# Two-layer differential attention and retention network with final RMS normalisation

A Trainium2 kernel in Tile, and a series of changes to it. Each change is traced through the code, then its result is given.

The kernel records its work as `Plan` operations with read and write lists, and `issue` later emits them in an order that `arrange` picks among those the recorded edges allow. Projections run as seven block products per `Unit` on the tensor engine, each operand split into a high and a low part, with `hi_of` on ACT and `lo_of` on DVE. SBUF is reused by tag: `view` caches one tile per tag and index, `place` makes a fresh one-slot tile under the same tag, and `Buf` records who holds which range. A claim of a range adds every recorded user of its previous holder as a predecessor, and later use of that holder fails an assertion. The retention phase walks 16 blocks of four tiles, paying off queued output products through `fill` while partial sums accumulate in DRAM by `dma_add`.

## The inputs

The reference program's inputs, by name, type and shape:

~~~text
x_prompt: float32 [1, 512, 1024]
x_sample: float32 [1, 512, 1024]
norm_g: float32 [2, 1024]
da_w_in: float32 [1, 1024, 8192]
da_lambda_q1: float32 [1, 128]
da_lambda_k1: float32 [1, 128]
da_lambda_q2: float32 [1, 128]
da_lambda_k2: float32 [1, 128]
da_subln_g: float32 [1, 256]
da_w_out: float32 [1, 2048, 1024]
ret_w_in: float32 [1, 1024, 6144]
ret_decay_fwd: float32 [1, 8]
ret_decay_bwd: float32 [1, 8]
ret_subln_g: float32 [1, 256]
ret_w_out: float32 [1, 2048, 1024]
final_norm_g: float32 [1024]
~~~

## The kernel

This version passes the check below. Parts that the changes do not touch are left out, as marked.

~~~python
import itertools
import math
from contextlib import ExitStack
import concourse.bass as bass
import concourse.tile as tile
from concourse import mybir
from concourse._compat import with_exitstack
F32 = mybir.dt.float32
F32R = mybir.dt.float32r
AF = mybir.ActivationFunctionType
ALU = mybir.AluOpType
AX = mybir.AxisListType
P = 128
S = 512
D = 1024
KT = D // P
NT = S // P
NH = 8
NG = 2
DI = 2048
SC = P ** -0.5
EPS = 1e-6
SUB_EPS = 1e-5
LAMBDA_INIT = 0.8 - 0.6 * math.exp(-0.3 * 0)
MAN = [mybir.EngineType.PE, mybir.EngineType.DVE, mybir.EngineType.Activation, mybir.EngineType.Pool,
       mybir.EngineType.SP]
ENGINES = ("PE", "ACT", "DVE", "POOL", "SP")
PASSES = ((0, 0), (0, 1), (1, 0))
WS_BUFS = 7
LAG = 4
B_OF = dict(P1="B11", P2="B21", P5="T1", P6="T2", P3="B22", P7="T3", P4="T4")
B_SLOT = dict(B11=0, B21=4, T1=8, T2=12, B22=16, T3=20, T4=24)
BANK_OF = dict(P1="x", P6="x", P7="x", P4="x", P5="z", P3="z", P2="y")
OPENS = ("P1", "P5", "P2")
SEQ = ("P1", "P2", "P5", "P6", "P3", "P7", "P4")
class Buf:
    def __init__(self, plan, tag, bufs, make, at=None):
        self.tag, self.make, self.tile = tag, make, None
        self.ring = plan.rings.setdefault(tag, [])
        self.nth = len(self.ring)
        self.ring.append(self)
        self.bufs = bufs
        self.users, self.first = [], None
        self.at = at(self.nth % bufs) if at else None
        self.taken = False
    @property
    def t(self):
        if self.tile is None:
            self.tile = self.make(self.nth % self.bufs)
        return self.tile
    def __getitem__(self, at):
        return self.t[at]
class Plan:
    WINDOW = 24
    AFTER = dict(PE=0.2, DVE=0.12, ACT=0.13, POOL=0.13, SP=0.0)
    BUS = 380.0
    AHEAD = 15.0
    def __init__(self):
        self.rings, self.state, self.ops, self.places = {}, {}, [], []
    def op(self, eng, cost, fn, r=(), w=(), lands=0.0, kb=0, load=False):
        n = len(self.ops)
        costs = eng if isinstance(eng, dict) else {eng: cost}
        preds, order = set(), set()
        for keys, writes in ((r, False), (w, True)):
            keys = [key if isinstance(key, tuple) else (key, None) for key in keys]
            for thing, part in keys:
                parts = self.state.setdefault(id(thing), {"thing": thing})
                if isinstance(thing, Buf):
                    if thing.nth + thing.bufs < len(thing.ring):
                        late = thing.ring[thing.nth + thing.bufs]
                        assert late.first is None, f"{thing.tag} {thing.nth} is used after its place was taken"
                    if thing.first is None:
                        assert writes, f"{thing.tag} is read before it is written"
                        thing.first = n
                        if thing.nth:
                            before = thing.ring[thing.nth - 1].first
                            assert before is not None, f"{thing.tag}: places are taken out of turn"
                            order.add(before)
                        if thing.nth >= thing.bufs:
                            preds.update(thing.ring[thing.nth - thing.bufs].users)
                        if thing.at:
                            lo, hi = thing.at
                            for b in [b for b in self.places if b.at[0] < hi and lo < b.at[1]]:
                                preds.update(b.users)
                                b.taken = True
                                self.places.remove(b)
                            self.places.append(thing)
                    elif thing.first != n:
                        assert not thing.taken, f"{thing.tag} {thing.nth} is used after its place was taken"
                        order.add(thing.first)
                    thing.users.append(n)
                for q, entry in parts.items():
                    if q == "thing" or not (part is None or q is None or q == part):
                        continue
                    if entry[0] is not None:
                        preds.add(entry[0])
                    if writes:
                        preds.update(entry[1])
                if writes:
                    if part is None:
                        for q in [q for q in parts if q != "thing"]:
                            del parts[q]
                    parts[part] = [n, []]
                else:
                    parts.setdefault(part, [None, []])[1].append(n)
        preds.discard(n)
        order -= preds
        self.ops.append((costs, fn, sorted(preds), sorted(order), lands, kb, load))
        return n
    def arrange(self, starts):
        import heapq
        ops = self.ops
        n_ops = len(ops)
        succs = [[] for _ in ops]
        for n, (_, _, preds, order, *_) in enumerate(ops):
            for p in preds + order:
                succs[p].append(n)
        late = [0.0] * n_ops
        recent = [0.0] * n_ops
        now = 0.0
        for n, op in enumerate(ops):
            if "PE" in op[0]:
                now = starts[n]
            recent[n] = now
        for n in range(n_ops - 1, -1, -1):
            costs, _, _, _, lands, kb, load = ops[n]
            cost = min(costs.values()) + lands + (1.0 if kb else 0.15)
            at = min((late[s] for s in succs[n]), default=None)
            at = recent[n] + 10.0 if at is None else at - cost
            late[n] = min(at, starts[n]) if "PE" in costs else at
        pe = [n for n in range(n_ops) if "PE" in ops[n][0]]
        place = {n: i for i, n in enumerate(pe)}
        left = [len(op[2]) + len(op[3]) for op in ops]
        ready = [0.0] * n_ops
        done = [False] * n_ops
        begin = [0.0] * n_ops
        free = {e: 0.0 for e in ENGINES}
# ... lines 138 to 142 left out
        def known(n):
            for e in ops[n][0]:
                heapq.heappush(soon[e], (ready[n], n))
        for n in range(n_ops):
            if not left[n]:
                known(n)
        while len(out) < n_ops:
            best = None
            for e in ENGINES:
# ... lines 152 to 158 left out
                if avail[e] and not (e == "PE" and avail[e][0][0] > head + self.WINDOW):
                    at = free[e]
                    if e == "SP" and ops[avail[e][0][1]][6] and avail[e][0][0] + drift - self.AHEAD > at:
                        at = avail[e][0][0] + drift - self.AHEAD
                        if soon[e]:
                            at = min(at, soon[e][0][0])
                elif soon[e]:
                    at = soon[e][0][0]
                if at is not None and (best is None or at < best[0]):
# ... lines 168 to 173 left out
            _, n = heapq.heappop(avail[e])
            costs, _, _, _, lands, kb, load = ops[n]
            done[n] = True
            begin[n] = at
            out.append((n, e))
            cost = costs[e]
            free[e] = at + cost
            end = at + cost + self.AFTER[e]
            if kb:
                bus = max(bus, at + cost) + kb / self.BUS
                end = max(at + cost + lands, bus + 2.0)
            if e == "PE":
                drift = at - starts[n]
                while head < len(pe) and done[pe[head]]:
                    head += 1
            for s in succs[n]:
                same = not kb and e in ops[s][0] and len(ops[s][0]) == 1
                after = at + cost if same else end
                if n in ops[s][3]:
                    after = at
                ready[s] = max(ready[s], after)
                left[s] -= 1
                if not left[s]:
                    known(s)
        return out, begin, max(free.values())
    def issue(self, rounds=3):
        starts, now = {}, 0.0
        for n, op in enumerate(self.ops):
            if "PE" in op[0]:
                starts[n] = now
                now += op[0]["PE"]
        best = None
        for _ in range(rounds):
# ... lines 207 to 211 left out
        for n, e in best[0]:
            costs, fn = self.ops[n][:2]
            if len(costs) > 1:
                fn(e)
            else:
# ... lines 217 to 225 left out
):
    nc = tc.nc
    xs = (x_prompt, x_sample)
    ys = (y_prompt, y_sample)
    plan = Plan()
    sm = ctx.enter_context(tc.tile_pool(name="sm", bufs=1))
    cp = ctx.enter_context(tc.tile_pool(name="cp", bufs=1))
    ar = ctx.enter_context(tc.tile_pool(name="ar", bufs=1))
    wk = ctx.enter_context(tc.tile_pool(name="wk", bufs=1))
    pj = ctx.enter_context(tc.tile_pool(name="pj", bufs=1, space=bass.MemoryType.PSUM))
    sc = ctx.enter_context(tc.tile_pool(name="sc", bufs=1, space=bass.MemoryType.PSUM))
    dr = ctx.enter_context(tc.tile_pool(name="dr", bufs=1, space=bass.MemoryType.DRAM))
    SIZE = dict(ws=1024, raw=1024, st=1024, c=512, e=512, m=512, os=1024, on=256, og=256)
    places = {}
    cnt = [0]
    def view(pool, tag, i, size, shape, dt=F32):
        if size % 16 and pool in (cp, wk):
            pool = sm
        if (tag, i) not in places:
            places[tag, i] = pool.tile([P, size], F32, tag=f"{tag}{i}", name=f"{tag}_{i}", bufs=1)
        n = math.prod(shape[1:])
        t = places[tag, i][0:shape[0], 0:n]
        if dt != F32:
            t = t.bitcast(dt)
        if len(shape) == 3:
            t = t.rearrange("p (a b) -> p a b", a=shape[1])
        elif len(shape) == 4:
            t = t.rearrange("p (a b c) -> p a b c", a=shape[1], b=shape[2])
        return t
    names = {}
    def where(name):
        lo = names.setdefault(name, (len(names) + 1) << 16)
        return lo, lo + 1024
    def work(tag, shape, bufs, dt=F32, name=None):
        size = SIZE.get(tag, shape[1])
        return Buf(plan, tag, bufs, lambda i: view(wk, tag, i, size, shape, dt), lambda i: where(f"{tag}{i}"))
    arena = ar.tile([P, 18 * 1024 + 80], F32R, tag="arena", name="arena")
    def shaped(t, shape):
        if len(shape) == 3:
            return t.rearrange("p (a b) -> p a b", a=shape[1])
        if len(shape) == 4:
            return t.rearrange("p (a b c) -> p a b c", a=shape[1], b=shape[2])
        return t
    def slot(n, shape, dt=F32R, shift=0, tag=None):
        size = math.prod(shape[1:])
        at = None if n in (12, 13) or n >= 20 else n if n < 12 else n - 2
        if at is None:
            assert not shift
            return place(f"b{n}", shape, dt, 1024, cp)
        assert dt == F32R
        lo = 32 + at * 1024 + shift
        return Buf(plan, f"b{n}", 1, lambda i: shaped(arena[:, lo:lo + size], shape), lambda i: (lo, lo + size))
    def place(name, shape, dt=F32, size=1024, pool=None):
        cnt[0] += 1
        label, n = f"b_{cnt[0]}", math.prod(shape[1:])
        def make(i):
            t = (pool or wk).tile([P, size], dt, tag=name, name=label, bufs=1)
            return shaped(t[0:shape[0], 0:n], shape)
        return Buf(plan, name, 1, make, lambda i: where(name))
    def late(kind, i, shape, dt=F32):
        name = LATE[kind][i]
        if isinstance(name, int):
            return slot(name, shape, dt)
        return place(name, shape, dt, 512 if name[0] in "cm" else 1024)
    def turns(kind, shape, dt=F32):
        i = cnt_of.get(kind, 0)
        cnt_of[kind] = i + 1
        return late(kind, i % len(LATE[kind]), shape, dt)
    cnt_of = {}
    LATE = dict(q0=["raw0"], k0=["raw1"], v0=["raw2", "raw3"], aT0=["st0", "st1", "st2", "os0"], sg0=["os1"], F0=["os2"],
                aT1=[0, 1, 2, 3], k1=[4], q1=[5], v1=[6, 7], AB=[8, 9, 10], sg1=[12], F1=[13], wa=[20], wb=[21], S4=[22],
                w=[11, 14, 15, 16, 17, 18, 19, "ws5", "ws6", 23, 24, 25, 26, 27],
                AS=["ws0", "ws1", "ws2", "ws3", "ws4"], O=["m0", "m1", "m2"], R=["m3", "c3"],
                x=[20, 21, "raw0", "raw1", "raw2", "raw3", "os1", "os2"])
    def const(shape, tag, dt=F32):
        return Buf(plan, tag, 1, lambda i: view(cp, tag, i, math.prod(shape[1:]), shape, dt), lambda i: where(tag))
    def ws_t(shape):
        return work("ws", shape, WS_BUFS, F32R)
    def raw_t(shape):
        return work("raw", shape, 4)
    def st_t(shape, name="st"):
        return work("st", shape, 3, name=name)
    def c_t(name="c"):
        return work("c", [P, S], 4, name=name)
    def e_t(name="e"):
        return work("e", [P, S], 8, name=name)
    def m_t(name="m"):
        return work("m", [P, S], 4, name=name)
    def os_t(dt=F32R, name="os"):
        return work("os", [P, 2, S], 3, dt, name)
    def col(n=1, tag="col", bufs=4):
        return work(tag, [P, n], bufs)
    BUFS = dict(pj=3, sc=2, o=2, tp=1, x0=1, x1=1, y=1, z=1)
    BANKS = dict(pj=0, sc=3, o=5, tp=7, x0=0, x1=7, y=1, z=2)
    def bank(tag, name=None):
        first = BANKS[tag]
        def make(i):
            n = first + i
            return view(pj if n < 3 else sc, "bank", n, S, [P, S])
        return Buf(plan, tag, BUFS[tag], make, lambda i: where(f"bank{first + i}"))
    def dram(shape, name):
        return dr.tile(shape, F32, tag=name, name=name)
    def run(gen):
        for _ in gen:
            pass
    def step(gen, n=1):
        for _ in range(n):
            next(gen, None)
    def act(n, fn, r, w):
        plan.op("ACT", 0.1 + 0.00083 * n, fn, r, w)
    def dve(n, fn, r, w):
        plan.op("DVE", 0.07 + 0.00104 * n, fn, r, w)
    def pool(n, fn, r, w):
        plan.op("POOL", 0.15 + 0.0024 * n, fn, r, w)
    def evac(n, out, src, scale, r, w, each=0.00115):
        def fn(e):
            if e == "ACT":
                nc.scalar.activation(out(), src(), AF.Copy, scale=scale())
            else:
                nc.vector.tensor_scalar(out(), src(), scale(), None, op0=ALU.mult)
        plan.op(dict(DVE=0.07 + each * n, ACT=0.1 + 0.00092 * n), 0, fn, r, w)
    def pe(cost, fn, r, w):
        plan.op("PE", cost, fn, r, w)
    def dma(out, in_, r, w, kb, eng=None):
        q = eng or nc.sync
        plan.op("SP" if eng is None else "ACT", 0.5, lambda: q.dma_start(out(), in_()), r, w, lands=2.0 + kb / 200.0,
                kb=kb, load=any(isinstance(k[0] if isinstance(k, tuple) else k, Buf) for k in w))
    def hi_of(n, dst, src, r, w):
        act(n, lambda: nc.scalar.copy(dst(), src()), r, w)
    def lo_of(n, dst, src, hi, r, w):
        dve(n, lambda: nc.vector.tensor_tensor(dst(), src(), hi().bitcast(F32), op=ALU.subtract), r, w)
# ... lines 357 to 378 left out
    def gain(layer, k):
        return gcol[:, layer * KT + k:layer * KT + k + 1]
    def load_tab(tab):
        c, s = const([P, S], "cos"), const([P, S], "sin")
        dma(lambda: c.t, lambda: tab[0], [], [c], 256)
        dma(lambda: s.t, lambda: tab[1], [], [s], 256)
        return c, s
    Bop = {}
    def make_b(layer, source):
        def parts(name, k, hi, lo, r):
            t = slot(B_SLOT[name] + k, [P, 2, S])
            hi(lambda: t[:, 0, :], r, [(t, 0)])
            lo(lambda: t[:, 1, :], lambda: t[:, 0, :], r + [(t, 0)], [(t, 1)])
            Bop[name, k] = t
        def split(name, k, src, key):
            parts(name, k, lambda out, r, w: hi_of(S, out, src, r, w),
                  lambda out, hi, r, w: lo_of(S, out, src, hi, r, w), [key])
        def scaled(out, ps, scale, less, r, w):
            dve(S, lambda: nc.vector.scalar_tensor_tensor(
                out(), ps.t, scale(), less(), op0=ALU.mult, op1=ALU.subtract), [ps, gcol] + r, w)
        def split_bank(name, k, ps, scale):
            parts(name, k, lambda out, r, w: plan.op(
                "ACT", 0.1 + 0.00092 * S,
                lambda: nc.scalar.activation(out(), ps.t, AF.Copy, scale=scale()), r + [gcol], w),
                lambda out, hi, r, w: scaled(out, ps, scale, lambda: hi().bitcast(F32), r[1:], w), [ps])
        def copy(out, ps, scale):
            evac(S, out[0], lambda: ps.t, scale, [ps, gcol], [out[1]])
        def sub(out, a, b):
            dve(S, lambda: nc.vector.tensor_tensor(out[0](), a[0](), b[0](), op=ALU.subtract),
                [a[1], b[1]], [out[1]])
        def half(t, i):
            return (lambda: t[:, i, :]), (t, i)
        def whole(t):
            return (lambda: t.t), t
# ... lines 413 to 415 left out
        for name, h, k0 in (("B11", h11, 0), ("B21", h21, 4)):
            for k in range(4):
# ... lines 418 to 420 left out
                yield
        t = [whole(e_t("h")), whole(e_t("h")), half(two[2], 0), half(two[2], 1)]
        for k in range(4):
            ps, scale = source(1, k)
# ... lines 425 to 434 left out
            yield
        for k in range(4):
            sub(h21[k], h21[k], t[k])
            split("T4", k, *h21[k])
            yield
    class Unit:
        def __init__(self, w, c0, kind, done, view=None):
            self.w, self.c0, self.kind, self.done = w, c0, kind, done
            self.view = view or (lambda r, i: r[:, :, i * P:(i + 1) * P])
            self.wide = kind == "wide"
            self.n_ws = 2 if self.wide else 1
            self.early = None
            self.ops, self.x, self.s = {}, {}, {}
            self.banks = {}
        def take(self, i, k):
            if (i, k) not in self.x:
                c0 = self.c0 + (256 * i if self.wide else 0)
                r = slot(self.early + k, [P, 4, 256], F32) if self.early is not None else raw_t([P, 4, 256])
                src = self.w[k * S:(k + 1) * S, c0:c0 + 256].rearrange("(k p) c -> p k c", p=P)
                dma(lambda: r.t, lambda: src, [], [r], 512)
                if self.wide:
                    self.x[i, k] = ((lambda: r.t), r)
                else:
                    for n in range(2):
                        self.x[n, k] = ((lambda n=n: self.view(r.t, n)), r)
            return self.x[i, k]
        def like(self, t):
            if self.wide or len(self.x[0, 0][0]().shape) == 3:
                return t
            return t.rearrange("p k (j i) -> p k j i", j=2)
        def prep(self, op):
            x = self.take
            n = 256 if self.wide else P
            def combine(a, b, fn):
                t = st_t([P, 4, n])
                out = ((lambda: self.like(t.t)), t)
                dve(4 * n, lambda: nc.vector.tensor_tensor(out[0](), a[0](), b[0](), op=fn), [a[1], b[1]], [t])
                return out
            if op == "P1":
                src = x(0, 0)
            elif op == "P2":
                src = x(0, 1)
            elif op == "P4":
                src = x(1, 1)
            elif op == "P5":
                src = self.s[1] = combine(x(1, 0), x(1, 1), ALU.add)
            elif op == "P6":
                src = self.s[2] = combine(self.s[1], x(0, 0), ALU.subtract)
            elif op == "P3":
                src = combine(x(0, 1), self.s[2], ALU.subtract)
            else:
# ... lines 486 to 490 left out
                s = ws_t([P, 2, 4, n])
                hi, lo = ((lambda: s[:, 0]), (s, 0)), ((lambda: s[:, 1]), (s, 1))
            hi_of(4 * n, lambda: self.like(hi[0]()), src[0], [src[1]], [hi[1]])
            lo_of(4 * n, lambda: self.like(lo[0]()), src[0], lambda: self.like(hi[0]()), [src[1], hi[1]], [lo[1]])
            self.ops[op] = (hi, lo)
            if op == "P2" and self.early is not None:
                self.early, self.x = None, {}
        def product(self, op):
            which = BANK_OF[op]
            n_banks = 2 if self.wide else 1
            opens = op in OPENS
            if opens:
                self.banks[which] = [bank(dict(x="pj", z="sc", y="o")[which], which) for _ in range(n_banks)]
            a, b = self.ops.pop(op), B_OF[op]
            bt = [Bop[b, k] for k in range(4)]
            reads = [q[1] for q in a] + bt
            def pair(ps):
                for k in range(4):
                    for i, (u, v) in enumerate(PASSES):
                        nc.tensor.matmul(
                            ps.t, a[u][0]()[:, k, :], bt[k][:, v, :], start=(opens and k == 0 and i == 0),
                            stop=(k == 3 and i == 2), skip_group_check=True)
            def wide(ps, t):
                for k in range(4):
                    for i, (u, v) in enumerate(PASSES):
# ... lines 516 to 519 left out
            if not self.wide:
                ps = self.banks[which][0]
                pe(2.79, lambda: pair(ps), reads, [ps])
                return
            for t in range(NT):
                ps = self.banks[which][t // 2]
                pe(1.43, lambda ps=ps, t=t: wide(ps, t), reads, [ps])
        def evac(self, op):
            n = 2 if self.wide else 1
            X, Z, Y = (self.banks.get(q) for q in "xzy")
            s = self.s
            def copies(banks):
                out = []
                for ps in banks:
                    c = c_t()
                    act(S, lambda c=c, ps=ps: nc.scalar.copy(c.t, ps.t), [ps], [c])
                    out.append(c)
                return out
            def sums(banks, cs):
                out = []
                for ps, c in zip(banks, cs):
# ... lines 541 to 627 left out
    def projections(units, early):
        units[2].early = early
        order = product_order(units)
        ready = 0
        for n, (u, op) in enumerate(order):
            while ready < len(order):
                v, p = order[ready]
                if sum(w.n_ws for w, _ in order[n:ready]) + v.n_ws > WS_BUFS:
                    break
                v.prep(p)
                ready += 1
            u.product(op)
            u.evac(op)
            yield
# ... lines 642 to 644 left out
        def square():
            if scale_col is None:
                nc.scalar.activation(o[:, 256:512], o[:, 0:256], AF.Square, accum_out=ss.t)
            else:
                nc.scalar.activation(o[:, 256:512], o[:, 0:256], AF.Square, scale=scale_col[0](), accum_out=ss.t)
# ... lines 650 to 657 left out
    def norm_apply(o, rr):
        on = work("on", [P, 256], 2)
        act(300, lambda: nc.scalar.activation(on.t, o[:, 0:256], AF.Copy, scale=rr.t), [(o, 0), rr], [on])
        return on
    def turn_o(o, on):
        def fn():
            for e in range(2):
                nc.tensor.transpose(o[:, 256 + e * P:256 + (e + 1) * P], on[:, e * P:(e + 1) * P], ident.t)
        pe(0.22, fn, [on, ident], [(o, 1)])
# ... lines 667 to 673 left out
    def new_oT(g):
        return [slot(16 + 2 * g + a, [P, 2, S], F32R, 32) for a in range(2)]
    def load_qk(src, i, shift):
        t = slot(i, [P, 2, S], F32R, shift)
        dma(lambda: t.t.bitcast(F32), lambda: src[0][src[1]], [src[0]], [t], 512)
        return t
# ... lines 680 to 687 left out
    def load_sg(src):
        t = os_t(F32, "sg")
        dma(lambda: t.t, lambda: src[:], [src], [t], 512)
        return t
    xN, wsn, halves, owed = {}, {}, {}, {}
    todo = []
    def fill(n, lag=0):
        for _ in range(n):
            if len(todo) > lag:
                todo.pop(0)()
    def new_xN(src):
        for g in range(NG):
            for t in range(NT):
                x = xN[g, t] = slot(20 + 4 * g + t, [P, D], F32)
                dma(lambda x=x: x.t, lambda g=g, t=t: src(g, t)[0], src(g, t)[1], [x], 512)
# ... lines 703 to 716 left out
        def fn():
            n = 0
            for e in range(2):
                for a, b in PASSES:
                    nc.tensor.matmul(ps.t, o[a][:, e, t * P:(t + 1) * P], u[b][:, e, :], start=(n == 0), stop=(n == 5))
                    n += 1
# ... lines 723 to 732 left out
    def owe(w, h, g, t, o, last):
        for i in range(2):
            owed[h, g] = owed.get((h, g), 0) + 1
            todo.append(lambda i=i: out_step(w, h, g, t, i, o, last))
    def settle(h, g):
        while owed.get((h, g)):
            fill(1)
    def row_norm(g, t):
        ss, r = halves.pop((g, t)), col(1, "rsf", 4)
        pool(60, lambda: nc.gpsimd.tensor_scalar(ss[1].t, ss[1].t, ss[0].t, D * EPS, op0=ALU.add, op1=ALU.add),
             ss, [ss[1]])
        pool(200, lambda: nc.gpsimd.tensor_tensor(r.t, ss[1].t, mhalf[:, 0:1], op=ALU.pow), [ss[1], mhalf], [r])
        return r
# ... lines 746 to 758 left out
    def half_view(r, i):
        return r.rearrange("p k (j two i) -> p k j two i", j=2, two=2)[:, :, :, i, :]
    def parity_view(r, i):
        return r.rearrange("p k (j i two) -> p k j i two", j=2, two=2)[:, :, :, :, i]
# ... lines 763 to 780 left out
    def units2(tab2):
        ropes = [Unit(w2, which * D + h * P, "pair",
                      rot_done({g: qk_d[1, which, h, g] for g in range(NG)}, tab2, which == 1), parity_view)
                 for h in range(0, NH, 2) for which in range(2)]
        gates = [Unit(w2, 2 * D + DI + h * 256, "pair", gate_done({g: g_d[1, h, g] for g in range(NG)}, 18))
                 for h in range(NH)]
        wides = [Unit(w2, 2 * D + h * 256, "wide",
                      v_done({(i, g): v_d[1, h + i, g] for i in range(2) for g in range(NG)}))
                 for h in range(0, NH, 2)]
        return mixed(ropes, gates, wides, 2)
# ... lines 791 to 805 left out
    TURN = itertools.cycle(["tp", "o", "sc", "o", "sc"])
# ... lines 807 to 822 left out
            def fn():
                for t in range(NT):
                    nc.tensor.transpose(ps[:, t * P:(t + 1) * P], xs_[t][:, k * P:(k + 1) * P], ident.t)
# ... lines 826 to 860 left out
    N = len(tiles)
    qk, vt, sg, oT = {}, {}, {}, {}
    st = [{} for _ in tiles]
    def fetch1(h, g):
        for j in range(2):
            for which in range(2):
                qk[h, g, j, which] = load_qk((qk_d[0, which, h, g], j), 4 * which + 2 * g + j, 16 * which)
        vt[h, g] = load_v(v_d[0, h, g], 8 + 2 * g)
        sg[h, g] = load_sg(g_d[0, h, g])
# ... lines 870 to 875 left out
            def fn(s=s, q=q, k=k):
                for n, (a, b) in enumerate(PASSES):
                    nc.tensor.matmul(s.t, q[:, a, t * P:(t + 1) * P], k[:, b, :], start=(n == 0), stop=(n == 2))
            pe(0.7, fn, [q, k], [s])
            st[i]['s'].append(s)
    def row_max(i):
        st[i]['nm'] = []
        for s in st[i]['s']:
            m = col(tag="nm")
            dve(S, lambda s=s, m=m: nc.vector.tensor_reduce(m.t, s.t, op=ALU.max, axis=AX.X, negate=True), [s], [m])
            st[i]['nm'].append(m)
# ... lines 887 to 906 left out
        def fn():
            for j in range(NT):
                nc.tensor.transpose(tp[:, j * P:(j + 1) * P], p[:, 0, j * P:(j + 1) * P], ident.t)
# ... lines 910 to 937 left out
    def finished(g, t):
        x = xN[g, t]
        dma(lambda: x_d[g, t][:], lambda: x.t, [x], [x_d[g, t]], 512)
        r = row_norm(g, t)
        evac(D, lambda: x.t, lambda: x.t, lambda: r.t, [x, r], [x], 0.00058)
        if (g, t) == (0, NT - 1):
            todo.extend([lambda: step(made, 1)] * 8)
    def at(f, i, n):
        if 0 <= i < n:
            f(i)
    fetch1(0, 0)
    fetch1(0, 1)
    new_xN(lambda g, t: (xs[g][0, t * P:(t + 1) * P, :], []))
    made = make_b(1, x_source(1, xN, lambda g: next(TURN) if g else "pj"))
    for i in range(N + 3):
        at(scores, i, N)
# ... lines 954 to 960 left out
        at(av, i - 2, N)
        if i < N and i % 4 == 2 and i > 4:
            nh, ng = tiles[i][0:2]
            if ng == 1 and nh + 1 < NH:
                fetch1(nh + 1, 0)
            elif ng == 0 and nh > 0:
                fetch1(nh, 1)
    while todo:
        fill(1)
    tab2 = load_tab(rot_tab)
    second_units = units2(tab2)
    step(made, 4)
    proj = projections(second_units, 12)
    step(proj, 6)
    run(made)
    run(proj)
    blocks = [(2 * p + i, g) for p in range(NH // 2) for g in range(NG) for i in range(2)]
    NB = len(blocks)
    qk, vt, sg, oT = {}, {}, {}, {}
    Fs, aTs, os_, ons = {}, {}, {}, {}
    def fetch2(b):
        h, g = blocks[b]
        for which in range(2):
            t = qk[b, which] = late("qk"[which] + str(b % 2), 0, [P, 2, S], F32R)
            src = qk_d[1, which, h - h % 2, g]
            dma(lambda t=t: t.t.bitcast(F32), lambda src=src: src[h % 2], [src], [t], 512)
        vt[b] = []
        for a in range(2):
# ... lines 989 to 993 left out
    def fetch_sg(b):
        t = sg[b] = late(f"sg{b % 2}", 0, [P, 2, S])
        src = g_d[(1, *blocks[b])]
        dma(lambda: t.t, lambda: src[:], [src], [t], 512)
    def decay(h):
# ... lines 999 to 1002 left out
        dve(P, lambda: nc.vector.tensor_scalar(
            mid.t, Fd[:, 384:512], 0.0, lr[:, 0, h:h + 1], op0=ALU.max, op1=ALU.mult), [(Fd, 1), lr], [mid])
        dve(P, lambda: nc.vector.tensor_scalar(
            mid2.t, Fd[:, 384:512], 0.0, lr[:, 1, h:h + 1], op0=ALU.min, op1=ALU.mult), [(Fd, 1), lr], [mid2])
        dve(P, lambda: nc.vector.tensor_tensor(mid.t, mid.t, mid2.t, op=ALU.add), [mid, mid2], [mid])
        act(384, lambda: nc.scalar.activation(Fd[:, 0:384], Fd[:, 0:384], AF.Exp, scale=lr[:, 1, h:h + 1]),
            [lr, (Fd, 0)], [(Fd, 0)])
        act(384, lambda: nc.scalar.activation(Fd[:, 512:896], Fd[:, 512:896], AF.Exp, scale=lr[:, 0, h:h + 1]),
            [lr, (Fd, 2)], [(Fd, 2)])
        act(P, lambda: nc.scalar.activation(Fd[:, 384:512], mid.t, AF.Exp), [mid], [(Fd, 1)])
        Fs[h] = Fd
    def score2(b, j):
        h, g = blocks[b]
        s = bank("sc", "s2")
        q, k = qk[b, 0], qk[b, 1]
        def fn():
            for i, (u, v) in enumerate(PASSES):
                nc.tensor.matmul(s.t, k[:, u, j * P:(j + 1) * P], q[:, v, :], start=(i == 0), stop=(i == 2))
        pe(0.7, fn, [q, k], [s])
        t1 = e_t("rt")
        F = Fs[h]
        dve(S, lambda: nc.vector.tensor_tensor(t1.t, s.t, F[:, 384 - P * j:896 - P * j], op=ALU.mult), [s, F], [t1])
        aT = late(f"aT{b % 2}", j, [P, 2, S], F32R)
        hi_of(S, lambda: aT[:, 0, :], lambda: t1.t, [t1], [(aT, 0)])
        lo_of(S, lambda: aT[:, 1, :], lambda: t1.t, lambda: aT[:, 0, :], [t1, (aT, 0)], [(aT, 1)])
        aTs[b, j] = aT
    def av2(b, t):
        o = bank("o")
        a_, v_ = [aTs[b, j] for j in range(NT)], vt[b]
        def fn():
            n = 0
            for u, v in PASSES:
# ... lines 1035 to 1041 left out
    def final_norm(g, t):
        r = row_norm(g, t)
        for i in range(2):
            x, at = xh[g, t], slice(i * S, (i + 1) * S)
            dve(S, lambda i=i, x=x, at=at: nc.vector.scalar_tensor_tensor(
                x[:, at], x[:, at], r.t, fin[i].t, op0=ALU.mult, op1=ALU.mult), [(x, i), r, fin[i]], [(x, i)])
            dma(lambda at=at: ys[g][0, t * P:(t + 1) * P, at], lambda x=x, at=at: x[:, at], [(x, i)], [], 256)
    W_AT = {op: i for i, op in enumerate(SEQ)}
    A_AT = dict(P5=0, P6=1, P3=2, P7=3)
    ROWS, LASTP = 2, NH // 2 - 1
    wop, R_, AB, AS, O2, xh, banks = {}, {}, {}, {}, {}, {}, {}
    wa = {}
    def dma_add(out, in_, r, w, kb):
        plan.op("POOL", 1.0, lambda: nc.gpsimd.dma_start(out(), in_(), accum_op=ALU.add), r, w, lands=5.5, kb=kb)
    def w_block(p, e, i):
        return wo2[p * S:(p + 1) * S, i * S:(i + 1) * S].rearrange("(h e p) c -> p h e c", h=2, e=2)[:, :, e, :]
    def w_split(p, op):
        e, i, tag = dict(P1=(0, 0, "wa"), P5=(0, 1, "wa"), P6=(1, 1, "wa"), P4=(1, 0, "wa"),
                         P2=(1, 0, "wb"), P3=(1, 1, "wb"), P7=(0, 1, "wb"))[op]
        if op in ("P1", "P2", "P3"):
            t = wa[tag] = late(tag, 0, [P, 2, S])
            dma(lambda: t.t, lambda: w_block(p, e, i), [], [t], 512)
        else:
            t = wa[tag]
            dma_add(lambda: t.t, lambda: w_block(p, e, i), [t], [t], 512)
        hi, lo = (late("w", 2 * W_AT[op] + a, [P, 2, S], F32R) for a in range(2))
        hi_of(1024, lambda: hi.t, lambda: t.t, [t], [hi])
        lo_of(1024, lambda: lo.t, lambda: t.t, lambda: hi.t, [t, hi], [lo])
        wop[op] = (hi, lo)
    def gate2(b, t):
# ... lines 1072 to 1074 left out
        if r == 0:
            R_[b, t // 2] = turns("R", [P, 2, 256])
        raw = R_[b, t // 2]
        out = (lambda: raw[:, :, here])
# ... lines 1079 to 1081 left out
        if t == 0:
            AB[b] = turns("AB", [P, 8, P], F32R)
        if t < 2:
            ab = AB[b]
# ... lines 1086 to 1093 left out
        def vec(at, a, c, flip, r):
            if flip:
                dve(256, lambda: nc.vector.scalar_tensor_tensor(
                    sums[:, at], a(), -1.0, c(), op0=ALU.mult, op1=ALU.subtract), r, [(sums, at)])
            else:
                dve(256, lambda: nc.vector.tensor_tensor(sums[:, at], a(), c(), op=ALU.subtract), r, [(sums, at)])
# ... lines 1100 to 1110 left out
    def out2(p, g, r, op):
# ... lines 1112 to 1114 left out
        if opens:
            banks[which, r] = bank("x%d" % r if which == "x" else which)
        ps, (hi, lo) = banks[which, r], wop[op]
        if op in ("P1", "P2"):
            A = [AB[b] for b in two]
            pick = (lambda t, u: t[:, 4 * r + 2 * u + (op == "P2")])
        elif op == "P4":
            A = [O2[b] for b in two]
            pick = (lambda t, u: t[:, u, r * P:(r + 1) * P])
        else:
            A = [AS[b, r] for b in two]
# ... lines 1126 to 1134 left out
        if p < LASTP:
            if (g, r) == (1, 1):
                w_split(p + 1, op)
            evac_add(g, r, op, ps)
        else:
            evac_last(g, r, op, ps)
    def add_to(g, t, i, src, r):
        dma_add(lambda: x_d[g, t][:, i * S:(i + 1) * S], src, r, [(x_d[g, t], i)], 256)
    kept = {}
    def evac_add(g, r, op, ps):
        def copy(scale):
            c = work("c", [P, S], 3)
            act(S, lambda: nc.scalar.activation(c.t, ps.t, AF.Copy, scale=scale), [ps], [c])
            return c
        def put(c, alu, t, i):
            e = e_t("out")
            dve(S, lambda: nc.vector.tensor_tensor(e.t, c.t, ps.t, op=alu), [c, ps], [e])
            add_to(g, t, i, lambda: e.t, [e])
        if op in ("P1", "P5", "P6"):
            kept[op] = copy(1.0 if op == "P1" else -1.0)
        elif op == "P2":
            put(kept["P1"], ALU.add, r, 0)
        elif op == "P3":
            put(kept["P6"], ALU.subtract, r, 1)
        elif op == "P7":
            put(kept["P5"], ALU.subtract, 2 + r, 1)
        else:
            e = e_t("out")
            act(S, lambda: nc.scalar.copy(e.t, ps.t), [ps], [e])
            add_to(g, 2 + r, 0, lambda: e.t, [e])
    def half_sum(g, t, i):
        ss, jk, x = col(1, "ssf", 4), e_t("jk"), xh[g, t]
        act(S + 120, lambda: nc.scalar.activation(jk.t, x[:, i * S:(i + 1) * S], AF.Square, accum_out=ss.t),
            [(x, i)], [jk, ss])
        halves.setdefault((g, t), []).append(ss)
        if len(halves[g, t]) == 2:
            final_norm(g, t)
    def evac_last(g, r, op, ps):
        for t, i, alu in dict(P1=[(r, 0, ALU.add)], P2=[(r, 0, ALU.add)], P5=[(2 + r, 1, ALU.subtract)],
                              P6=[(r, 1, ALU.subtract)], P3=[(r, 1, ALU.subtract)],
                              P7=[(2 + r, 1, ALU.subtract)], P4=[(2 + r, 0, ALU.add)])[op]:
            x, at = xh[g, t], slice(i * S, (i + 1) * S)
            dve(S, lambda: nc.vector.tensor_tensor(x[:, at], x[:, at], ps.t, op=alu), [ps, (x, i)], [(x, i)])
            if op in ("P2", "P3", "P7", "P4"):
                half_sum(g, t, i)
    def take_x(g):
        for n, t in enumerate((0, 2, 1, 3)):
            x = xh[g, t] = late("x", 4 * g + n, [P, D])
            for i in range(2):
                dma(lambda x=x, i=i: x[:, i * S:(i + 1) * S], lambda t=t, i=i: x_d[g, t][:, i * S:(i + 1) * S],
                    [(x_d[g, t], i)], [(x, i)], 256)
    def owe2(p, g):
        rows = [[(r, op) for op in SEQ] for r in range(ROWS)]
        order = rows[0][:-1] + rows[1][:1] + rows[0][-1:] + rows[1][1:]
        if p == LASTP:
# ... lines 1190 to 1193 left out
    fetch2(1)
    decay(0)
    fin = [const([P, S], n) for n in ("cos", "sin")]
    for i in range(2):
        dma(lambda i=i: fin[i].t,
            lambda i=i: final_norm_g.rearrange("(o n) -> o n", o=1)[0:1, i * S:(i + 1) * S].partition_broadcast(P),
            [], [fin[i]], 256)
        act(S, lambda i=i: nc.scalar.activation(fin[i].t, fin[i].t, AF.Copy, scale=math.sqrt(D)), [fin[i]], [fin[i]])
    tiles2 = [(b, t) for b in range(NB) for t in range(NT)]
    N2 = len(tiles2)
    owed.clear()
    fetch_sg(0)
    for op in SEQ:
        w_split(0, op)
    for j in range(NT):
        score2(0, j)
    paid = 0
    for i in range(N2 + 2):
        if i < N2:
            b, t = tiles2[i]
            if b + 1 < NB:
                if t == 0 and blocks[b + 1][1] == 0:
                    decay(blocks[b + 1][0])
                score2(b + 1, t)
                if t == 1:
                    fetch_sg(b + 1)
            if i % 8 != 7:
                fill(1)
            av2(b, t)
            if t == 3 and b + 2 < NB:
                fetch2(b + 2)
        if i % 8 or i == N2:
            fill(1)
        if 0 <= i - 1 < N2:
            b1, t1 = tiles2[i - 1]
            turn_o(os_[b1, t1], ons[b1, t1])
            gate2(b1, t1)
            if b1 % 2 and t1 == 3:
                owe2(b1 // 4, b1 // 2 % 2)
    while todo:
        fill(1)
    with tc.manual_schedule(engines=set(MAN)):
        plan.issue()
_INS = ['x_prompt', 'x_sample', 'norm_g', 'da_w_in', 'da_lambda_q1', 'da_lambda_k1', 'da_lambda_q2',
        'da_lambda_k2', 'da_subln_g', 'da_w_out', 'ret_w_in', 'ret_decay_fwd', 'ret_decay_bwd',
        'ret_subln_g', 'ret_w_out', 'final_norm_g']
_OUTS = [((1, S, D), 'float32'), ((1, S, D), 'float32')]
# ... lines 1241 to 1243 left out
    def tab(inv):
        ang = (pos * inv[None, :].astype(np.float32)).astype(np.float32).astype(np.float64)
        c = np.cos(ang).astype(np.float32).T
        s = np.sin(ang).astype(np.float32).T
        return np.ascontiguousarray(np.stack([np.concatenate([c, c]), np.concatenate([s, s])]))
# ... lines 1249 to 1255 left out
def kernel(**inputs):
# ... lines 1257 to 1264 left out
    for name, a in named:
        arrays[f"in_{name}_dram"] = a
        args.append(nc.dram_tensor(f"in_{name}_dram", a.shape, _mybir.dt.from_np(a.dtype), kind="ExternalInput").ap())
    for i, (shape, dtype) in enumerate(_OUTS):
        dt = _mybir.dt.from_np(_np.dtype(dtype))
        args.append(nc.dram_tensor(f"out_{i}_dram", shape, dt, kind="ExternalOutput").ap())
# ... lines 1271 to 1276 left out
~~~

## The check

Each version is built for the chip and then run in the instruction-level simulator with its race detector on. The run must end, and the outputs must be finite and agree with the reference within bounds. A version can fail by a data race (a PSUM bank conflict among them), a semaphore race, a deadlock, NaN or inf, wrong values, a read of memory that it has not written, or a refusal by the build. The simulator fills memory that was never written with NaN and refuses most reads of bytes that still belong to an earlier tile. Tile gives a tile its slot at its first write; tiles of one tag take their slots in the order in which the code first writes them, while other ready work may be reordered; a deadlock over slots is found when the kernel is built.

## Change 1, to the kernel above

~~~diff
--- before.py
+++ after.py
@@ -286,7 +286,7 @@
         name = LATE[kind][i]
         if isinstance(name, int):
             return slot(name, shape, dt)
-        return place(name, shape, dt, 512 if name[0] in "cm" else 1024)
+        return place(name, shape, dt, 512 if name[0] in "cme" else 1024)
     def turns(kind, shape, dt=F32):
         i = cnt_of.get(kind, 0)
         cnt_of[kind] = i + 1
@@ -295,8 +295,8 @@
     LATE = dict(q0=["raw0"], k0=["raw1"], v0=["raw2", "raw3"], aT0=["st0", "st1", "st2", "os0"], sg0=["os1"], F0=["os2"],
                 aT1=[0, 1, 2, 3], k1=[4], q1=[5], v1=[6, 7], AB=[8, 9, 10], sg1=[12], F1=[13], wa=[20], wb=[21], S4=[22],
                 w=[11, 14, 15, 16, 17, 18, 19, "ws5", "ws6", 23, 24, 25, 26, 27],
-                AS=["ws0", "ws1", "ws2", "ws3", "ws4"], O=["m0", "m1", "m2"], R=["m3", "c3"],
-                x=[20, 21, "raw0", "raw1", "raw2", "raw3", "os1", "os2"])
+                AS=["ws0", "ws1", "ws2", "ws3", "ws4"], O=["m1", "m2", "m3"], rt=["e0", "e1", "e2"], out=["e3", "e4", "e5", "e6", "e7"], R=["m0", "c3"],
+                x=["raw0", "raw1", 20, 21, "raw2", "raw3", "os1", "os2"])
     def const(shape, tag, dt=F32):
         return Buf(plan, tag, 1, lambda i: view(cp, tag, i, math.prod(shape[1:]), shape, dt), lambda i: where(tag))
     def ws_t(shape):
~~~

The change moves `O` to `m1`–`m3` and `R` to `m0` and `c3`, reorders the `x` list to begin with `raw0` and `raw1`, adds `rt` and `out` entries, and sizes `e` places at 512. Two things are to be checked: whether every buffer that `take_x(0)` claims has had its last earlier use recorded, and whether `O` and `R` fit and outlive their readers in their new places.

`take_x` uses entries `4 * g + n`, so group 0 gets `raw0`, `raw1`, 20 and 21, the same four entries on other rows. They serve pair 3, whose group 0 is owed at `b1` = 13, `t1` = 3, in iteration 56. `raw0` and `raw1` hold `q0` and `k0`; the last even block is 14, and `score2(14, 3)` reads them in iteration 55. 20 and 21 hold `wa` and `wb`; their last `w_split` calls sit in the 14 items owed in iteration 48. `fill` pops 13 in iterations 49 to 55 and one in 56, above `owe2`. Every earlier use is recorded, so the claims collect it.

`R` is `[P, 2, 256]`, 512 words, and `O2` is read as two runs of 256; `m` and `c` places have 512. `O` still rotates over three tags and `R` over two, from the same five. Each claim takes the users of the range's previous holder as predecessors, through `preds.update(b.users)`, so readers finish first. `work("c", [P, S], 3)` reaches only `c0` to `c2`, never `c3`. `score2` and `evac_add` still call `e_t`, so `rt` and `out` are unused.

Verdict: it passes the check.

Result: the version passed the check.

## Change 2, on top of change 1

This one passes the check and is taken as given; some later changes start from it.

~~~diff
--- before.py
+++ after.py
@@ -27,6 +27,7 @@
 ENGINES = ("PE", "ACT", "DVE", "POOL", "SP")
 PASSES = ((0, 0), (0, 1), (1, 0))
 WS_BUFS = 7
+LEFT = 4
 LAG = 4
 B_OF = dict(P1="B11", P2="B21", P5="T1", P6="T2", P3="B22", P7="T3", P4="T4")
 B_SLOT = dict(B11=0, B21=4, T1=8, T2=12, B22=16, T3=20, T4=24)
@@ -56,8 +57,8 @@
     BUS = 380.0
     AHEAD = 15.0
     def __init__(self):
-        self.rings, self.state, self.ops, self.places = {}, {}, [], []
-    def op(self, eng, cost, fn, r=(), w=(), lands=0.0, kb=0, load=False):
+        self.rings, self.state, self.ops, self.places, self.holds = {}, {}, [], [], {}
+    def op(self, eng, cost, fn, r=(), w=(), lands=0.0, kb=0, load=False, hold=0.0):
         n = len(self.ops)
         costs = eng if isinstance(eng, dict) else {eng: cost}
         preds, order = set(), set()
@@ -106,6 +107,8 @@
         preds.discard(n)
         order -= preds
         self.ops.append((costs, fn, sorted(preds), sorted(order), lands, kb, load))
+        if hold:
+            self.holds[n] = hold
         return n
     def arrange(self, starts):
         import heapq
@@ -191,7 +194,7 @@
                 after = at + cost if same else end
                 if n in ops[s][3]:
                     after = at
-                ready[s] = max(ready[s], after)
+                ready[s] = max(ready[s], after + self.holds.get(s, 0.0))
                 left[s] -= 1
                 if not left[s]:
                     known(s)
@@ -280,6 +283,7 @@
         label, n = f"b_{cnt[0]}", math.prod(shape[1:])
         def make(i):
             t = (pool or wk).tile([P, size], dt, tag=name, name=label, bufs=1)
+            places.pop((name.rstrip("0123456789"), int(name.lstrip("abcdefghijklmnopqrstuvwxyz"))), None)
             return shaped(t[0:shape[0], 0:n], shape)
         return Buf(plan, name, 1, make, lambda i: where(name))
     def late(kind, i, shape, dt=F32):
@@ -444,6 +448,7 @@
             self.wide = kind == "wide"
             self.n_ws = 2 if self.wide else 1
             self.early = None
+            self.z = "sc"
             self.ops, self.x, self.s = {}, {}, {}
             self.banks = {}
         def take(self, i, k):
@@ -500,7 +505,7 @@
             n_banks = 2 if self.wide else 1
             opens = op in OPENS
             if opens:
-                self.banks[which] = [bank(dict(x="pj", z="sc", y="o")[which], which) for _ in range(n_banks)]
+                self.banks[which] = [bank(dict(x="pj", z=self.z, y="o")[which], which) for _ in range(n_banks)]
             a, b = self.ops.pop(op), B_OF[op]
             bt = [Bop[b, k] for k in range(4)]
             reads = [q[1] for q in a] + bt
@@ -970,10 +975,11 @@
     tab2 = load_tab(rot_tab)
     second_units = units2(tab2)
     step(made, 4)
+    second_units[-1].z = "tp"
     proj = projections(second_units, 12)
     step(proj, 6)
     run(made)
-    run(proj)
+    step(proj, 7 * len(second_units) - 6 - LEFT)
     blocks = [(2 * p + i, g) for p in range(NH // 2) for g in range(NG) for i in range(2)]
     NB = len(blocks)
     qk, vt, sg, oT = {}, {}, {}, {}
@@ -1019,7 +1025,7 @@
             for i, (u, v) in enumerate(PASSES):
                 nc.tensor.matmul(s.t, k[:, u, j * P:(j + 1) * P], q[:, v, :], start=(i == 0), stop=(i == 2))
         pe(0.7, fn, [q, k], [s])
-        t1 = e_t("rt")
+        t1 = turns("rt", [P, S])
         F = Fs[h]
         dve(S, lambda: nc.vector.tensor_tensor(t1.t, s.t, F[:, 384 - P * j:896 - P * j], op=ALU.mult), [s, F], [t1])
         aT = late(f"aT{b % 2}", j, [P, 2, S], F32R)
@@ -1051,8 +1057,8 @@
     ROWS, LASTP = 2, NH // 2 - 1
     wop, R_, AB, AS, O2, xh, banks = {}, {}, {}, {}, {}, {}, {}
     wa = {}
-    def dma_add(out, in_, r, w, kb):
-        plan.op("POOL", 1.0, lambda: nc.gpsimd.dma_start(out(), in_(), accum_op=ALU.add), r, w, lands=5.5, kb=kb)
+    def dma_add(out, in_, r, w, kb, hold=5.0):
+        plan.op("POOL", 1.0, lambda: nc.gpsimd.dma_start(out(), in_(), accum_op=ALU.add), r, w, lands=5.5, kb=kb, hold=hold)
     def w_block(p, e, i):
         return wo2[p * S:(p + 1) * S, i * S:(i + 1) * S].rearrange("(h e p) c -> p h e c", h=2, e=2)[:, :, e, :]
     def w_split(p, op):
@@ -1147,7 +1153,7 @@
             act(S, lambda: nc.scalar.activation(c.t, ps.t, AF.Copy, scale=scale), [ps], [c])
             return c
         def put(c, alu, t, i):
-            e = e_t("out")
+            e = turns("out", [P, S])
             dve(S, lambda: nc.vector.tensor_tensor(e.t, c.t, ps.t, op=alu), [c, ps], [e])
             add_to(g, t, i, lambda: e.t, [e])
         if op in ("P1", "P5", "P6"):
@@ -1159,11 +1165,11 @@
         elif op == "P7":
             put(kept["P5"], ALU.subtract, 2 + r, 1)
         else:
-            e = e_t("out")
+            e = turns("out", [P, S])
             act(S, lambda: nc.scalar.copy(e.t, ps.t), [ps], [e])
             add_to(g, 2 + r, 0, lambda: e.t, [e])
     def half_sum(g, t, i):
-        ss, jk, x = col(1, "ssf", 4), e_t("jk"), xh[g, t]
+        ss, jk, x = col(1, "ssf", 4), turns("out", [P, S]), xh[g, t]
         act(S + 120, lambda: nc.scalar.activation(jk.t, x[:, i * S:(i + 1) * S], AF.Square, accum_out=ss.t),
             [(x, i)], [jk, ss])
         halves.setdefault((g, t), []).append(ss)
@@ -1203,12 +1209,15 @@
     N2 = len(tiles2)
     owed.clear()
     fetch_sg(0)
-    for op in SEQ:
-        w_split(0, op)
     for j in range(NT):
         score2(0, j)
-    paid = 0
     for i in range(N2 + 2):
+        if i < LEFT:
+            step(proj)
+        elif i == LEFT:
+            run(proj)
+            for op in SEQ:
+                w_split(0, op)
         if i < N2:
             b, t = tiles2[i]
             if b + 1 < NB:
~~~

## Change 3, on top of change 1

~~~diff
--- before.py
+++ after.py
@@ -27,6 +27,7 @@
 ENGINES = ("PE", "ACT", "DVE", "POOL", "SP")
 PASSES = ((0, 0), (0, 1), (1, 0))
 WS_BUFS = 7
+LEFT = 4
 LAG = 4
 B_OF = dict(P1="B11", P2="B21", P5="T1", P6="T2", P3="B22", P7="T3", P4="T4")
 B_SLOT = dict(B11=0, B21=4, T1=8, T2=12, B22=16, T3=20, T4=24)
@@ -56,8 +57,8 @@
     BUS = 380.0
     AHEAD = 15.0
     def __init__(self):
-        self.rings, self.state, self.ops, self.places = {}, {}, [], []
-    def op(self, eng, cost, fn, r=(), w=(), lands=0.0, kb=0, load=False):
+        self.rings, self.state, self.ops, self.places, self.holds = {}, {}, [], [], {}
+    def op(self, eng, cost, fn, r=(), w=(), lands=0.0, kb=0, load=False, hold=0.0):
         n = len(self.ops)
         costs = eng if isinstance(eng, dict) else {eng: cost}
         preds, order = set(), set()
@@ -106,6 +107,8 @@
         preds.discard(n)
         order -= preds
         self.ops.append((costs, fn, sorted(preds), sorted(order), lands, kb, load))
+        if hold:
+            self.holds[n] = hold
         return n
     def arrange(self, starts):
         import heapq
@@ -444,6 +447,7 @@
             self.wide = kind == "wide"
             self.n_ws = 2 if self.wide else 1
             self.early = None
+            self.z = "sc"
             self.ops, self.x, self.s = {}, {}, {}
             self.banks = {}
         def take(self, i, k):
@@ -500,7 +504,7 @@
             n_banks = 2 if self.wide else 1
             opens = op in OPENS
             if opens:
-                self.banks[which] = [bank(dict(x="pj", z="sc", y="o")[which], which) for _ in range(n_banks)]
+                self.banks[which] = [bank(dict(x="pj", z=self.z, y="o")[which], which) for _ in range(n_banks)]
             a, b = self.ops.pop(op), B_OF[op]
             bt = [Bop[b, k] for k in range(4)]
             reads = [q[1] for q in a] + bt
@@ -970,10 +974,11 @@
     tab2 = load_tab(rot_tab)
     second_units = units2(tab2)
     step(made, 4)
+    second_units[-1].z = "tp"
     proj = projections(second_units, 12)
     step(proj, 6)
     run(made)
-    run(proj)
+    step(proj, 7 * len(second_units) - 6 - LEFT)
     blocks = [(2 * p + i, g) for p in range(NH // 2) for g in range(NG) for i in range(2)]
     NB = len(blocks)
     qk, vt, sg, oT = {}, {}, {}, {}
@@ -1147,7 +1152,7 @@
             act(S, lambda: nc.scalar.activation(c.t, ps.t, AF.Copy, scale=scale), [ps], [c])
             return c
         def put(c, alu, t, i):
-            e = e_t("out")
+            e = turns("out", [P, S])
             dve(S, lambda: nc.vector.tensor_tensor(e.t, c.t, ps.t, op=alu), [c, ps], [e])
             add_to(g, t, i, lambda: e.t, [e])
         if op in ("P1", "P5", "P6"):
@@ -1159,7 +1164,7 @@
         elif op == "P7":
             put(kept["P5"], ALU.subtract, 2 + r, 1)
         else:
-            e = e_t("out")
+            e = turns("out", [P, S])
             act(S, lambda: nc.scalar.copy(e.t, ps.t), [ps], [e])
             add_to(g, 2 + r, 0, lambda: e.t, [e])
     def half_sum(g, t, i):
~~~

The change stops `proj` `LEFT` steps before its end, sets the last unit's `z` bank to `tp`, adds a `hold` argument that no caller passes, and places two `out` buffers under `e` tags. Two things are to be checked: whether every `proj` step that writes DRAM read by the retention blocks is emitted, and whether `e_t("rt")` and `e_t("jk")` always reach a live tile once `out` places use `e3`–`e7`.

`proj` yields once per product, seven per unit. `step(proj, 6)` and the shortened `step` take all but four, and no later line steps `proj`. The last four products and their `evac` are never recorded, although the units' callbacks carry `qk_d`, `g_d` and `v_d`, which `fetch2` and `fetch_sg` load. That is a second fault, but it needs a running program, and the build stops earlier.

P2 is the second item owed by `owe2(0, 0)` in iteration 8, so `put` claims the first `out` place, `e3`, in iteration 9. Its DVE `tensor_tensor` writes a new tile of tag `e3`, which has one slot, held by the tile cached in `places["e", 3]`. `score2` still calls `e_t("rt")` each iteration over eight indices, so by iteration 17 index 3 returns, and `view` hands out the cached tile.

The plan puts that `rt` write behind `put`, and both are on DVE. `put` waits for the slot; the slot waits for the cached tile's last access; that access waits behind `put`. The circle closes, and loads into `raw2` stall behind unfinished `av2` readers.

Verdict: it deadlocks.

Result: the version deadlocked.

~~~text
DeadlockException: Deadlock detected!
Tile b_149_13315 (needed by I-13316, InstTensorTensor from kernel.py::1156) is waiting for a slot of tag 'e3' of pool 'wk' (bufs=1); all of that tag's slots are held by e_3_501.
Tile b_154_13428 (needed by I-13429, InstDMACopy from kernel.py::354) is waiting for a slot of tag 'raw2' of pool 'wk' (bufs=1); all of that tag's slots are held by b_130_13105.
If the tiles on a line above must be live at the same time, raise bufs= for their tag or give some of them another tag.
  line 1276, in kernel: with _tile.TileContext(nc) as tc:
~~~

## Change 4, on top of change 2

~~~diff
--- before.py
+++ after.py
@@ -194,7 +194,7 @@
                 after = at + cost if same else end
                 if n in ops[s][3]:
                     after = at
-                ready[s] = max(ready[s], after + self.holds.get(s, 0.0))
+                ready[s] = max(ready[s], after)
                 left[s] -= 1
                 if not left[s]:
                     known(s)
@@ -283,7 +283,6 @@
         label, n = f"b_{cnt[0]}", math.prod(shape[1:])
         def make(i):
             t = (pool or wk).tile([P, size], dt, tag=name, name=label, bufs=1)
-            places.pop((name.rstrip("0123456789"), int(name.lstrip("abcdefghijklmnopqrstuvwxyz"))), None)
             return shaped(t[0:shape[0], 0:n], shape)
         return Buf(plan, name, 1, make, lambda i: where(name))
     def late(kind, i, shape, dt=F32):
@@ -975,11 +974,10 @@
     tab2 = load_tab(rot_tab)
     second_units = units2(tab2)
     step(made, 4)
-    second_units[-1].z = "tp"
     proj = projections(second_units, 12)
     step(proj, 6)
     run(made)
-    step(proj, 7 * len(second_units) - 6 - LEFT)
+    run(proj)
     blocks = [(2 * p + i, g) for p in range(NH // 2) for g in range(NG) for i in range(2)]
     NB = len(blocks)
     qk, vt, sg, oT = {}, {}, {}, {}
~~~

The change runs `proj` to its end before the retention blocks, returns the last `z` bank to `sc`, ignores holds in `arrange`, and removes `places.pop` from `place`. Two things are to be checked: whether no cached view of a tag is used after a `place` has taken that tag, and whether `step(proj)` and `w_split(0, op)` inside the loop leave every operand ready for its reader.

In retention `rt` takes `e0` to `e2`, and `out` and `jk` take `e3` to `e7`, all through `turns`; `score2`, `evac_add` and `half_sum` contain no `e_t`. `made` and `proj` run to their ends before `blocks` is built, so their `e_t` views are recorded before the first `e` place. That place takes the last view's users as predecessors. In issue order every access to the cached tile precedes it, the slot is released, and only place tiles follow under the tag. `work("c", [P, S], 3)` keeps using cached `c0` to `c2`, while `R` takes `c3` and `m0`.

`step(proj)` in iterations 0 to 3 meets an exhausted generator, and `next(gen, None)` returns `None`. All `z` work on `sc` is recorded before `score2(0, 0)`, and through the ring of two each later claim of an `sc` bank waits for the users of that bank's previous holder. `w_split(0, op)` fills all seven `wop` entries in iteration 4; the first `owe2` is in iteration 8. Its `w` list shares no entry with slots 0 to 10, 12, 13 and 22. Ignoring holds changes only `ready` times; `left` still counts every predecessor.

Verdict: it passes the check.

Result: the version passed the check.

## Change 5, on top of change 2

~~~diff
--- before.py
+++ after.py
@@ -1025,7 +1025,7 @@
             for i, (u, v) in enumerate(PASSES):
                 nc.tensor.matmul(s.t, k[:, u, j * P:(j + 1) * P], q[:, v, :], start=(i == 0), stop=(i == 2))
         pe(0.7, fn, [q, k], [s])
-        t1 = turns("rt", [P, S])
+        t1 = e_t("rt")
         F = Fs[h]
         dve(S, lambda: nc.vector.tensor_tensor(t1.t, s.t, F[:, 384 - P * j:896 - P * j], op=ALU.mult), [s, F], [t1])
         aT = late(f"aT{b % 2}", j, [P, 2, S], F32R)
@@ -1057,8 +1057,8 @@
     ROWS, LASTP = 2, NH // 2 - 1
     wop, R_, AB, AS, O2, xh, banks = {}, {}, {}, {}, {}, {}, {}
     wa = {}
-    def dma_add(out, in_, r, w, kb, hold=5.0):
-        plan.op("POOL", 1.0, lambda: nc.gpsimd.dma_start(out(), in_(), accum_op=ALU.add), r, w, lands=5.5, kb=kb, hold=hold)
+    def dma_add(out, in_, r, w, kb):
+        plan.op("POOL", 1.0, lambda: nc.gpsimd.dma_start(out(), in_(), accum_op=ALU.add), r, w, lands=5.5, kb=kb)
     def w_block(p, e, i):
         return wo2[p * S:(p + 1) * S, i * S:(i + 1) * S].rearrange("(h e p) c -> p h e c", h=2, e=2)[:, :, e, :]
     def w_split(p, op):
~~~

The change takes the `score2` temporary from `e_t("rt")` instead of `turns("rt", [P, S])` and removes the hold from `dma_add`. Two things are to be checked: whether `e_t("rt")` buffers and `out` places sharing `e3`–`e7` are each claimed only after the other's last use, and whether `dma_add` keeps all its dependencies when `arrange` may issue it earlier.

`score2` writes `t1` with one DVE operation and reads it with `hi_of` and `lo_of` before it returns. `put` writes `e` and records its `add_to` DMA at once; `jk` has a single operation. So when either kind claims one of `e3` to `e7`, the other's uses are already recorded: `preds.update(b.users)` takes them all, the DMA included. `make` in `place` pops the cached entry, so the next `e_t` of that index allocates a new tile instead of the older one. Each tile of the one-slot tag is first written after the last access of the one before, and its release is never behind its successor.

`dma_add` still passes `r` and `w` to `plan.op`; without `hold`, `self.holds.get(s, 0.0)` gives 0.0. An operation becomes known only when `left[s]` reaches zero, so it follows each predecessor. The Trainium skill's page "DMA: Bandwidth & Descriptors" says an accumulate loses another write that lands between its read and its write. Here adds to one `(x_d[g, t], i)` stay chained by that key, and `wa` adds name `t` as read and written, behind its earlier load and both splits.

Verdict: it passes the check.

Result: the version passed the check.
